# A change to a kernel

A Trainium2 kernel in Tile. Each change is traced through the code before it is run; then its result is given, and at the end why.

## The inputs

From the reference program:

~~~python
D_MODEL = 2048
BATCH = 1
SEQ = 512
DEPTH = 1
PLE_DIM = 256
A_HEADS = 16
A_KV_GROUPS = 4
A_REP = A_HEADS // A_KV_GROUPS
HEAD_DIM = 64
A_WIDTH = A_HEADS * HEAD_DIM
A_KV_WIDTH = A_KV_GROUPS * HEAD_DIM
CMP_LEN = 32
CMP_STRIDE = 16
CMP_RATIO = CMP_LEN // CMP_STRIDE
SEL_BLOCK = 64
SEL_TOP_N = 16
WINDOW = 512
Q_BLOCK = 128
FORCE_BONUS = 1000.0
B_WIDTH = D_MODEL // 2
B_GROUPS = 8
B_GROUP_DIM = B_WIDTH // B_GROUPS
B_CHUNK = 128
N_BRANCHES = 2
NEG = -1e30
EPS = 1e-6
IN_SPLITS = [A_WIDTH,
             6 * A_KV_WIDTH,
             3 * A_HEADS,
             A_WIDTH,
             2 * B_WIDTH,
             B_WIDTH,
             N_BRANCHES * D_MODEL]
IN_WIDTH = int(sum(IN_SPLITS))
SPLIT_IDX = [int(c) for c in np.cumsum(IN_SPLITS)[:-1]]
kernel_name = "hybrid_nsa_gmlp_gated_block"
_drawn_inputs = setup_inputs
def setup_inputs(seed: int = 0) -> dict:
    key = jax.random.key(seed)
    ks = jax.random.split(key, 24)
    f32 = jnp.float32
    nrm = lambda k, shape, sc: jax.random.normal(k, shape, f32) * sc
    L = DEPTH
    return {
        "x": nrm(ks[0], (BATCH, SEQ, D_MODEL), 1.0),
        "p": nrm(ks[1], (DEPTH, BATCH, SEQ, PLE_DIM), 1.0),
        "norm_g": 1.0 + nrm(ks[2], (L, D_MODEL), 0.05),
        "w_in": nrm(ks[3], (L, D_MODEL, IN_WIDTH), D_MODEL ** -0.5),
        "cmp_pe_k": nrm(ks[4], (L, CMP_LEN, HEAD_DIM), 0.1),
        "cmp_w1_k": nrm(ks[5], (L, CMP_LEN, HEAD_DIM, HEAD_DIM), (CMP_LEN * HEAD_DIM) ** -0.5),
        "cmp_w2_k": nrm(ks[6], (L, HEAD_DIM, HEAD_DIM), HEAD_DIM ** -0.5),
        "cmp_pe_v": nrm(ks[7], (L, CMP_LEN, HEAD_DIM), 0.1),
        "cmp_w1_v": nrm(ks[8], (L, CMP_LEN, HEAD_DIM, HEAD_DIM), (CMP_LEN * HEAD_DIM) ** -0.5),
        "cmp_w2_v": nrm(ks[9], (L, HEAD_DIM, HEAD_DIM), HEAD_DIM ** -0.5),
        "ln_v_g": 1.0 + nrm(ks[10], (L, B_WIDTH), 0.05),
        "ln_v_b": nrm(ks[11], (L, B_WIDTH), 0.02),
        "sgu_w": nrm(ks[12], (L, B_GROUPS, B_CHUNK, B_CHUNK), B_CHUNK ** -0.5),
        "sgu_b": 1.0 + nrm(ks[13], (L, B_GROUPS, B_CHUNK), 0.05),
        "w_up_a": nrm(ks[14], (L, A_WIDTH, D_MODEL), A_WIDTH ** -0.5),
        "w_up_b": nrm(ks[15], (L, B_WIDTH, D_MODEL), B_WIDTH ** -0.5),
        "w_out": nrm(ks[16], (L, D_MODEL, D_MODEL), D_MODEL ** -0.5),
        "w_ple": nrm(ks[17], (L, PLE_DIM, D_MODEL), PLE_DIM ** -0.5),
        "w_ple_gate": nrm(ks[18], (L, D_MODEL, D_MODEL), D_MODEL ** -0.5),
        "final_g": 1.0 + nrm(ks[19], (D_MODEL,), 0.05),
    }
def setup_inputs(seed=0):
    import zlib
    import numpy as np
    out = dict(_drawn_inputs(seed))
    spreads = {}
    factors = {'norm_g': 2.693,
     'cmp_pe_k': 8.0,
     'cmp_w1_k': 4.451,
     'cmp_w2_k': 4.421,
     'cmp_pe_v': 21.044,
     'ln_v_g': 8.0,
     'ln_v_b': 33.621,
     'sgu_b': 6.026}
    for name, (base, spread) in spreads.items():
        noise = np.random.default_rng([zlib.crc32(name.encode()), seed]).standard_normal(out[name].shape)
        drawn = base * np.exp(spread * noise) if base else spread * noise
        out[name] = __import__('jax').numpy.asarray(drawn.astype(out[name].dtype))
    for name, factor in factors.items():
        out[name] = (out[name] * factor).astype(out[name].dtype)
    return out
~~~

## The kernel

This version passes the check below. Parts that the changes do not touch are left out, as marked.

~~~python
# ... lines 1 to 6 stand in the diff
from concourse import mybir
from concourse._compat import with_exitstack
from concourse.masks import make_identity
F32 = mybir.dt.float32
F32R = mybir.dt.float32r
BF16 = mybir.dt.bfloat16
AF = mybir.ActivationFunctionType
ALU = mybir.AluOpType
AX = mybir.AxisListType
PSUM = bass.MemoryType.PSUM
P = 128
S = 512
D = 2048
TT = S // P
KT = D // P
HEADS = 16
GROUPS = 4
HD = 64
NCMP = 32
EPS = 1e-6
MASKED = -3.0e32
C_Q, C_KV, C_G, C_ZA, C_UV, C_ZB, C_M = 0, 1024, 2560, 2608, 3632, 5680, 6704
SLOPE = [float(v) for v in np.power(
    np.float32(2.0), -8.0 * np.arange(1, HEADS + 1, dtype=np.float32) / HEADS).astype(np.float32)]
class Job:
    def __init__(self, name, kind, w, c0, cols, kt, act, evac, banks=None, tail=0):
        self.name, self.kind, self.w, self.c0, self.cols, self.kt = name, kind, w, c0, cols, kt
# ... lines 34 to 40 stand in the diff
                      pe_k, w1_k, w2_k, pe_v, w1_v, w2_v, ln_g, ln_b, sgu_w, sgu_b,
                      w_up_a, w_up_b, w_out, w_ple, w_ple_gate, final_g, out):
    nc = tc.nc
    x, out = x[0], out[0]
    p = p[0, 0]
    norm_g, w_in, ln_g, ln_b, sgu_w, sgu_b = norm_g[0], w_in[0], ln_g[0], ln_b[0], sgu_w[0], sgu_b[0]
    pe_k, w1_k, w2_k, pe_v, w1_v, w2_v = pe_k[0], w1_k[0], w2_k[0], pe_v[0], w1_v[0], w2_v[0]
    w_up_a, w_up_b, w_out, w_ple, w_ple_gate = w_up_a[0], w_up_b[0], w_out[0], w_ple[0], w_ple_gate[0]
    ctx.enter_context(tc.manual_schedule())
    const = ctx.enter_context(tc.tile_pool(name="const", bufs=1))
    stream = ctx.enter_context(tc.tile_pool(name="stream", bufs=3))
    acts = ctx.enter_context(tc.tile_pool(name="acts", bufs=1))
    psum = ctx.enter_context(tc.tile_pool(name="psum", bufs=2, space=PSUM))
    def bank(kind, name):
        return psum.tile([P, 512], F32, tag=kind, name=name)
    ident = const.tile([P, P], F32, name="ident")
    make_identity(nc, ident)
# ... lines 58 to 65 left out
    ph_act = ExitStack()
    edge = ctx.enter_context(tc.tile_pool(name="edge", bufs=1, side="right"))
    edge.tile([P, 56], F32, name="pad_r")
    actp = ph_act.enter_context(tc.tile_pool(name="actp", bufs=1, side="right"))
    act_h = actp.tile([P, KT, S], F32R, name="act_h")
    act_l = actp.tile([P, KT, S], F32R, name="act_l")
    ob_h = acts.tile([P, 8, S], F32R, name="ob_h")
    ob_l = acts.tile([P, 8, S], F32R, name="ob_l")
# ... lines 74 to 79 left out
    def high(hi, src, scale=None):
        if scale is None:
            nc.scalar.copy(hi, src)
        else:
            nc.scalar.mul(hi, src, scale)
    def low(hi, lo, src, scale=None):
        if scale is None:
            nc.vector.tensor_tensor(out=lo, in0=src, in1=hi.bitcast(F32), op=ALU.subtract)
        else:
            nc.vector.scalar_tensor_tensor(out=lo, in0=src, scalar=scale, in1=hi.bitcast(F32),
                                           op0=ALU.mult, op1=ALU.subtract)
    def split(hi, lo, src, scale=None, later=False):
        high(hi, src, scale)
        if later:
            deferred.append(lambda: low(hi, lo, src, scale))
        else:
            low(hi, lo, src, scale)
    jobs, subs, loads = [], [], []
    background = deque()
    rings = {"raw": 3, "b11": 4, "b12": 4}
    ring_loads = {tag: [] for tag in rings}
    last_sub, before = [], []
    def add_load(tag, src, n, cols):
        r = ring_loads[tag]
        before.append(r[-rings[tag]] if len(r) >= rings[tag] else None)
        r.append(len(loads))
        loads.append((tag, src, n, cols))
        last_sub.append(None)
        return len(loads) - 1
    def weights(job, k, n, c0):
        return job.w[k * P:(k + n) * P, c0:c0 + job.cols].rearrange("(k p) c -> p k c", p=P)
    def add_job(job):
        jobs.append(job)
# ... lines 113 to 125 stand in the diff
                subs.append((job, p, j, ld))
            return
        first = 0
        while first < job.kt:
            n = min(job.per_load, job.kt - first)
            li = add_load("raw", weights(job, first, n, job.c0), n, job.cols)
            for k in range(first, first + n, job.per_sub):
                last_sub[li] = len(subs)
                subs.append((job, k, min(job.per_sub, first + n - k), (li, first)))
            first += n
    raw, parts = {}, {}
    state = {"loads": 0, "sum": 0, "high": 0, "low": 0, "ahead": 0, "more": 1, "pops": 2, "due": 0}
    def load_to(i):
        while state["loads"] <= min(i, len(loads) - 1):
            tag, src, n, cols = loads[state["loads"]]
            if tag == "raw":
                t = stream.tile([P, n, cols], F32, tag="raw", name="raw")
            else:
                t = quad["pool"].tile([P, n, cols], F32, tag=tag, name=tag, bufs=rings[tag])
            nc.sync.dma_start(t, src)
            raw[state["loads"]] = t
            state["loads"] += 1
    def load_next():
        while state["loads"] < len(loads):
            b = before[state["loads"]]
            if b is not None and last_sub[b] >= state["low"]:
                return
            if loads[state["loads"]][0] != "raw" and "pool" not in quad:
                return
            load_to(state["loads"])
    quad = {}
# ... lines 157 to 167 left out
        job, k, n, ld = subs[i]
# ... lines 169 to 171 left out
    def split_to(i, more=1):
        while state["high"] < len(subs):
# ... lines 174 to 184 left out
            src = source(h)
            high(hi, src)
            parts[h] = [hi, None, src]
            state["high"] += 1
        sum_to(i + 1)
        while state["low"] <= min(i, len(subs) - 1):
            job, k, n, ld = subs[state["low"]]
            pt = parts[state["low"]]
            if job.kind == "S":
                pt[1] = quad["pool"].tile([P, 2, job.cols], F32R, tag="ls", name="ls", bufs=3)
            elif k >= job.kt - job.tail:
                pt[1] = f_tiles["tl"][:, k - job.kt + job.tail:][:, :n]
            else:
                pt[1] = stream.tile([P, n, job.cols], F32R, tag="lo", name="lo")
            low(*pt)
            state["low"] += 1
            load_next()
    done = set()
    def pop():
        state["due"] += state["pops"]
        while state["due"] >= 1:
            state["due"] -= 1
            if background:
                background.popleft()()
    def gemm():
        si = 0
        for job in jobs:
# ... lines 212 to 218 stand in the diff
                    hi, lo, _ = parts.pop(si)
                    si += 1
                    b = BANK_OF[p]
                    if b not in sets:
# ... lines 223 to 229 stand in the diff
                            go = p not in "152"
                            nc.tensor.matmul(o, ah, hi[:, i], start=st, stop=False, skip_group_check=go)
                            nc.tensor.matmul(o, ah, lo[:, i], start=False, stop=False, skip_group_check=go)
# ... lines 233 to 241 stand in the diff
            if job.kind == "T":
                ps = bank("g", "ps_" + job.name)
            else:
                ps = [bank(b, f"ps_{job.name}{t}") for t, b in enumerate(job.banks)]
            k = 0
            while k < job.kt - job.tail:
                flush()
                split_to(si + state["ahead"] + (k if job.tail else 0), state["more"])
# ... lines 250 to 252 left out
                for j in range(n):
                    ah, al = job.act(k)
                    st, sp = k == 0, k == job.kt - 1
                    if job.kind == "T":
                        nc.tensor.matmul(ps, hi[:, j], ah, start=st, stop=False)
                        nc.tensor.matmul(ps, hi[:, j], al, start=False, stop=False)
                        nc.tensor.matmul(ps, lo[:, j], ah, start=False, stop=sp)
                        if not sp:
                            yield
                    else:
                        ahead = st and job is jobs[0]
                        for t in range(TT if ahead else 0):
                            nc.tensor.matmul(ps[t], ah[:, t * P:t * P + P], hi[:, j], start=True, stop=False)
                        for t in range(TT):
                            o, sl = ps[t][:, :job.cols], slice(t * P, t * P + P)
                            if not ahead:
                                nc.tensor.matmul(o, ah[:, sl], hi[:, j], start=st, stop=False)
# ... lines 270 to 296 left out
    def fill(n):
        for _ in range(n):
            next(run, None)
    def finish(name):
        while name not in done:
            next(run)
        flush()
# ... lines 304 to 311 left out
        def f(ps):
            g0, g1 = kk(b, 2 * a), kk(b, 2 * a + 1)
            lo_r, up_r = slice(0, 64), slice(64, 128)
            for dst, srow, g in ((lo_r, lo_r, g0), (up_r, up_r, g1), (up_r, lo_r, g0), (lo_r, up_r, g1)):
                nc.scalar.copy(ob_h[dst, g], ps[srow])
            for dst, srow, g in ((lo_r, lo_r, g0), (up_r, up_r, g1), (up_r, lo_r, g0), (lo_r, up_r, g1)):
                nc.vector.tensor_tensor(out=ob_l[dst, g], in0=ps[srow], in1=ob_h[srow, g].bitcast(F32),
                                        op=ALU.subtract)
        return f
    def evac_v(b):
        def f(ps):
            for t in range(TT):
                src = ps[t][:, :256].rearrange("p (g d) -> p g d", g=GROUPS)
                split(vt[:, b, t, :, 0:HD], vt[:, b, t, :, HD:], src)
                if b == 1:
                    nc.scalar.activation(gates[:, t], ps[t][:, 256:304], AF.Tanh, scale=0.5)
                    nc.vector.tensor_scalar(out=gates[:, t], in0=gates[:, t], scalar1=1.0, scalar2=0.5,
                                            op0=ALU.add, op1=ALU.mult)
# ... lines 330 to 332 left out
        def f(ps):
            for hh in range(2):
                h = 2 * ft + hh
                sc = 0.125 / SLOPE[h]
                q = mid.tile([P, S], F32R, tag="qs", name=f"qs{h}", bufs=6)
                a = slice(64 * hh, 64 * hh + 64)
                b = slice(64 - 64 * hh, 128 - 64 * hh)
                split(q[a], q[b], ps[a], sc, later=True)
                qs[h] = q
# ... lines 342 to 344 left out
    def evac_za(ft):
        def f(ps):
            halves = [slice(a, a + 256) for a in (256, 0) if (ft, a) in half_done]
            if halves:
                t = tmp_pool["p"].tile([P, S], F32, tag="zt", name="zt", bufs=tmp_pool["n"])
            else:
                t = o32[:, ft]
                half_done.update(((ft, 0), (ft, 256)))
            nc.scalar.activation(t, ps, AF.Tanh, scale=0.5)
            def gate():
                nc.vector.scalar_tensor_tensor(out=t, in0=t, scalar=1.0, in1=ps, op0=ALU.add, op1=ALU.mult)
                for sl in halves:
                    nc.gpsimd.tensor_tensor(out=o32[:, ft, sl], in0=o32[:, ft, sl], in1=t[:, sl], op=ALU.mult)
                if len(halves) == 1:
                    a = 256 - halves[0].start
                    nc.gpsimd.tensor_copy(o32[:, ft, a:a + 256], t[:, a:a + 256])
                    half_done.add((ft, a))
            deferred.append(gate)
        return f
    xs, ys = ("g", "g", "s", "s"), ("t", "t", "o", "o")
    vs_b, vw_b = ("t", "t", "s", "s"), ("o", "o", "t", "t")
    tok = {}
    def evac_c(which, a):
        def f(ps):
            th, tl = (tok[i][:, :, which] for i in "hl")
            src = ps.rearrange("p (n o e) -> p e o n", n=NCMP, o=8)
            halves = slice(0, 64), slice(64, 128)
            part = [(halves[e], halves[r], 2 * a + r, e) for r in range(2) for e in range(2)]
            for dst, srow, g, e in part:
                nc.scalar.copy(th[dst, :, g, :NCMP], src[srow, e])
            def rest():
                for dst, srow, g, e in part:
                    nc.vector.tensor_tensor(out=tl[dst, :, g, :NCMP], in0=src[srow, e],
                                            in1=th[dst, :, g, :NCMP].bitcast(F32), op=ALU.subtract)
            deferred.append(rest)
        return f
# ... lines 381 to 387 stand in the diff
    def evac_ple(cg):
        def f(ps):
            o = pl_in["out"][:, cg]
            for t in ((0, 1, 2, 3), (2, 3, 0, 1))[cg % 4 == 2]:
                if "dddd dddd aaaa adad".split()[cg][t] == "a":
                    nc.scalar.copy(o[:, t], ps[t])
                else:
                    nc.vector.tensor_copy(o[:, t], ps[t])
# ... lines 396 to 398 left out
    for cg in range(4):
        job = Job(f"pl{cg}", "N", w_ple, 512 * cg, 512, 2, lambda k: (pl_in["h"][:, k], pl_in["l"][:, k]),
                  evac_ple(cg), (xs, ys)[cg % 2])
        if cg == 0:
            job.per_load = 1
        add_job(job)
    for a in range(2):
        add_job(Job(f"kc{a}", "T", w_in, C_KV + 128 * a, 128, KT, h_act, evac_c(0, a)))
    for a in range(2):
        add_job(Job(f"vc{a}", "T", w_in, C_KV + 256 + 128 * a, 128, KT, h_act, evac_c(1, a)))
    for b, c in ((0, 512), (1, 1024)):
        for a in range(2):
            add_job(Job(f"k{b}{a}", "T", w_in, C_KV + c + 128 * a, 128, KT, h_act, evac_k(b, a)))
    add_job(Job("vs", "N", w_in, C_KV + 768, 256, KT, h_act, evac_v(0), vs_b))
    add_job(Job("vw", "N", w_in, C_KV + 1280, 304, KT, h_act, evac_v(1), vw_b))
    def q_job(ft):
        add_job(Job(f"q{ft}", "T", w_in, C_Q + 128 * ft, 128, KT, h_act, evac_q(ft)))
# ... lines 416 to 421 left out
    mix = {}
    def block(t, c):
        return slice(t * P, t * P + P), slice(c, c + 512)
# ... lines 425 to 427 left out
        def f(ps):
            for t in range(TT):
                tag, bufs = (("v", 2), ("v", 2), ("g0", 1), ("g1", 1))[t]
                o = mix["pool"].tile([P, 512], F32, tag=tag, name="u", bufs=bufs)
                nc.scalar.activation(o, ps[t], AF.Gelu_apprx_tanh)
                nc.gpsimd.dma_start(u_dram[block(t, 512 * c)], o)
# ... lines 434 to 444 left out
    def evac_quad(final):
        keep = {}
        def e(p, ps):
            if p in "156":
                tag, pool, bufs = {"1": ("s1", quad["pool"], 2), "5": ("hi", stream, 4), "6": ("lo", stream, 3)}[p]
                keep[p] = [pool.tile([P, 512], F32, tag=tag, name="keep" + p, bufs=bufs) for _ in range(2)]
                for t in range(2):
                    nc.scalar.copy(keep[p][t], ps[t])
            elif p in "372":
                other, row, c = {"3": ("6", 0, 512), "7": ("5", 2, 512), "2": ("1", 0, 0)}[p]
                for t in range(2):
                    o = keep[other][t]
                    nc.vector.tensor_tensor(out=o, in0=ps[t], in1=o, op=ALU.add)
                    later(lambda o=o, t=t: final(row + t, c, o, o))
            else:
                for t in range(2):
                    final(2 + t, 0, stream.tile([P, 512], F32, tag="hi", name="c21", bufs=4), ps[t])
        return e
    def final_vn(t, c, o, src):
        nc.scalar.activation(o, src, AF.Gelu_apprx_tanh)
        def rest():
            nc.vector.bn_stats(bst[:, t, c // 512], o)
            nc.gpsimd.dma_start(vn_dram[block(t, c)], o)
        later(rest)
    def final_zb(t, c, o, src):
        g = mix["pool"].tile([P, 512], F32, tag="v", name="g", bufs=2)
        nc.scalar.activation(g, src, AF.Tanh, scale=0.5)
        def rest():
            nc.vector.scalar_tensor_tensor(out=o, in0=g, scalar=1.0, in1=src, op0=ALU.add, op1=ALU.mult)
            nc.gpsimd.dma_start(zb_dram[block(t, c)], o)
        deferred.append(rest)
    for c in range(2):
        add_job(Job(f"u{c}", "N", w_in, C_UV + 512 * c, 512, KT, h_act, evac_u(c), (ys, xs)[c]))
# ... lines 478 to 487 stand in the diff
            nc.scalar.activation(o, src, AF.Tanh, scale=0.5)
            nc.gpsimd.dma_start(gate_dram[n][block(t, c0 + c)], o)
        return f
    for q, (c, n) in enumerate(((0, 0), (0, 1), (1024, 0), (1024, 1))):
# ... lines 492 to 514 stand in the diff
                sl = x2[:, t, 512 * cg:512 * cg + 512]
                nc.vector.tensor_tensor(out=sl, in0=sl, in1=ps[t], op=ALU.add)
        return e
# ... lines 518 to 524 stand in the diff
                                       op0=ALU.add, op1=ALU.mult)
        sl = x2[:, t, 512 * cg:512 * cg + 512]
        nc.vector.scalar_tensor_tensor(out=sl, in0=sg, scalar=0.5, in1=sl, op0=ALU.mult, op1=ALU.add)
        return sl
    def evac_ple_gate(cg):
        def e(ps):
            sg = [f_tiles["pool"].tile([P, 512], F32, tag="sg", name="sg", bufs=4) for _ in range(TT)]
            for t in range(TT):
                nc.scalar.activation(sg[t], ps[t], AF.Tanh, scale=0.5)
            def add(t):
                ple_add(cg, t, sg[t], ple_t[cg])
            def squares(t):
                sl = x2[:, t, 512 * cg:512 * cg + 512]
                nc.scalar.activation(sg[t], sl, AF.Square, accum_out=f_tiles["ss"][:, t, cg:cg + 1])
                nc.gpsimd.tensor_tensor(out=sl, in0=sl, in1=f_tiles["fg"][:, 512 * cg:512 * cg + 512], op=ALU.mult)
            for t in range(TT):
                background.append(lambda t=t: add(t))
                background.append(lambda t=t: squares(t))
        return e
    def evac_last(ps, t):
# ... lines 545 to 552 left out
        nc.vector.tensor_reduce(out=r[:, t, 0:1], in_=ss[:, t, 0:3], axis=AX.X, op=ALU.add)
# ... lines 554 to 578 left out
    for cg in range(4):
# ... lines 580 to 582 left out
    with tc.tile_pool(name="xin", bufs=4, side="right") as xin:
# ... lines 584 to 590 left out
        st = xin.tile([P, TT, 2], F32, name="st", bufs=1)
# ... lines 592 to 649 left out
        for cg in range(4):
# ... lines 651 to 663 left out
    mid = ph_ab.enter_context(tc.tile_pool(name="mid", bufs=1))
# ... lines 665 to 669 left out
    orow = ph_o.enter_context(tc.tile_pool(name="orow", bufs=1, side="right"))
    o32 = orow.tile([P, 8, S], F32, name="o32")
    b0 = mid.tile([P, S], F32, name="b0")
    c0 = mid.tile([P, TT, NCMP], F32, name="c0")
    cm = mid.tile([P, NCMP], F32, name="cm")
    nc.gpsimd.iota(b0, pattern=[[1, S]], base=-384, channel_multiplier=-1, allow_small_or_imprecise_dtypes=True)
    nc.gpsimd.affine_select(out=b0, in_=b0, pattern=[[-1, S]], compare_op=ALU.is_ge, fill=MASKED,
                            base=384, channel_multiplier=1)
    nc.gpsimd.iota(c0, pattern=[[-P, TT], [16, NCMP]], base=31, channel_multiplier=-1,
                   allow_small_or_imprecise_dtypes=True)
# ... lines 680 to 684 left out
    with tc.tile_pool(name="cmp", bufs=1) as cmp:
# ... lines 686 to 702 left out
        for n in range(2):
            b = bank("t", "ps_pe")
            nc.tensor.transpose(b[:, :NCMP], pet[n].rearrange("l i d -> l (i d)"), ident[:NCMP, :NCMP])
            src = b[:, :NCMP].rearrange("p (s o e) -> p e o s", s=2, o=8)
# ... lines 707 to 717 left out
        for m in range(16):
            o, st, sp = hid[m // 8], m % 8 == 0, m % 8 == 7
# ... lines 720 to 754 left out
    att = ph_b.enter_context(tc.tile_pool(name="att", bufs=1))
    tmp_pool.update(p=att, n=1)
# ... lines 757 to 760 left out
    slots = []
    for ft in range(8):
        slots += [(ft, 3, (0,)), (ft, 3, (1,)), (ft, 2, (0,)), (ft, 2, (1,)), (ft, 1, (0, 1)), (ft, 0, (0, 1))]
    prob, obank, oc_t, pct_t = {}, {}, {}, {}
    def scores(s):
        ft, i, br = slots[s]
        finish(f"q{ft}")
        g, n = ft // 2, (i + 1) * P
        st = att.tile([P, 2, 2, 2], F32, tag="st", name="st", bufs=6)
# ... lines 770 to 792 left out
    def weigh(s):
        ft, i, br = slots[s]
        n, nb = (i + 1) * P, len(br)
        pts, st = prob[s]
# ... lines 797 to 804 left out
        ft, i, br = slots[s]
# ... lines 806 to 815 left out
        ft, i, br = slots[s]
# ... lines 817 to 829 left out
    def values(s, bi):
        ft, i, br = slots[s]
# ... lines 832 to 837 left out
        for e, (j, k) in enumerate(bl[bi]):
            w = vt[:, br[j], k, g]
            first = br[j] == 0 and bi == 0 and e == 0
# ... lines 841 to 845 left out
    def fold(ft, hf):
# ... lines 847 to 854 left out
        def add():
# ... lines 856 to 865 left out
        for ft in (2 * g, 2 * g + 1):
# ... lines 867 to 875 left out
    def cmp_softmax(g):
# ... lines 877 to 880 left out
        st = att.tile([P, 2, TT, 4], F32, tag="cst", name="cst", bufs=2)
# ... lines 882 to 893 left out
    def cmp_weigh(g):
        c, st = pct_t["c"]
# ... lines 896 to 925 left out
    for s in range(n + 3):
        events = []
        if s < n:
            ft, j = slots[s][0], s % 6
            events.append((scores, s))
        if 1 <= s <= n:
            events.append((weigh, s - 1))
# ... lines 933 to 935 left out
        if s < n:
            if ft % 2 == 1 and ft < 7 and j == 3:
                events.append((cmp_keys, (ft + 1) // 2))
            if ft % 2 == 1 and ft < 7 and j == 5:
                events.append((cmp_scores, (ft + 1) // 2))
            if ft % 2 == 0 and ft > 0 and j in (1, 2, 4):
                events.append(({1: cmp_softmax, 2: cmp_weigh, 4: cmp_transpose}[j], ft // 2))
            if j == (3 if ft % 2 else 5):
                events.append((cmp_values, ft))
        events += tq[1:] + vq[1:]
        share = per_period / sum(e[0] not in off_pe for e in events)
        for e in events:
            if e[0] not in off_pe:
                flush()
            e[0](*e[1:])
            if e[0] not in off_pe:
                credit += share
                fill(int(credit))
                credit -= int(credit)
    finish("za7")
    flush()
# ... lines 957 to 967 stand in the diff
        h11, l11, h21, l21 = (a[:, k1, t] for t in (lo_t, hi_t) for a in (act_h, act_l))
        h12, l12, h22, l22 = (a[:, k2, t] for t in (lo_t, hi_t) for a in (act_h, act_l))
        w = {}
        def op(a, b, f):
            nc.vector.tensor_tensor(out=w["t"], in0=a.bitcast(F32) if a is not None else w["t"],
                                    in1=b.bitcast(F32) if b is not None else w["t"], op=f)
        def first():
            w["t"] = quad["pool"].tile([P, 2, 256], F32, tag="s1", name="sum", bufs=2)
            op(h21, h22, ALU.add)
            op(None, l21, ALU.add)
        def s1():
            op(None, l22, ALU.add)
            split(ob_h[:, k1, lo_t], ob_h[:, k1, hi_t], w["t"])
        def s2():
            op(None, h11, ALU.subtract)
            op(None, l11, ALU.subtract)
# ... lines 984 to 995 stand in the diff
            op(None, l11, ALU.add)
        def s3_high():
            op(None, l21, ALU.subtract)
            w["o"] = quad["pool"].tile([P, 2, S], F32R, tag="ls", name="stage", bufs=3)
            high(w["o"][:, :, lo_t], w["t"])
        def s3_low():
# ... lines 1002 to 1012 stand in the diff
    nc.sync.dma_start(bn, sgu_b)
    nc.gpsimd.memset(tri, 1.0)
    nc.gpsimd.affine_select(out=tri, in_=tri, pattern=[[1, P]], compare_op=ALU.is_ge, fill=0.0,
                            base=0, channel_multiplier=-1)
    fill(16)
    for hf in range(2):
        b = bank("s", "ps_w")
        for j in range(4):
# ... lines 1021 to 1026 stand in the diff
    nc.vector.tensor_copy(sgu_bt, b[:, :8])
    while background:
        fill(1)
    ph_o.close()
# ... lines 1031 to 1038 stand in the diff
        nc.gpsimd.dma_start(a[:, 0:8, 256:512], s3_dram[:, i])
    finish("zb")
    ln = {}
    def aggregate():
        for t in range(TT):
            nc.vector.bn_aggr(mv[:, t], bst[:, t])
        nc.scalar.activation(sd, mv[:, :, 1], AF.Sqrt, bias=eps_t)
        nc.vector.reciprocal(sd, sd)
    def ln_rows(c):
        for tag, src in (("g0", ln_g), ("g1", ln_b)):
            ln[tag] = mix["pool"].tile([P, 512], F32, tag=tag, name="l" + tag)
            nc.gpsimd.dma_start(ln[tag], bass.AP(tensor=src.tensor, offset=src.offset + 512 * c, ap=[[0, P], [1, 512]]))
    def ln_load(t, c):
        ln[t, c] = mix["pool"].tile([P, 512], F32, tag="v", name="v", bufs=2)
        nc.gpsimd.dma_start(ln[t, c], vn_dram[block(t, c * 512)])
    def ln_affine(t, c):
        v = ln.pop((t, c))
        nc.vector.scalar_tensor_tensor(out=v, in0=v, scalar=mv[:, t, 0:1], in1=ln["g0"], op0=ALU.subtract, op1=ALU.mult)
        nc.vector.scalar_tensor_tensor(out=v, in0=v, scalar=sd[:, t:t + 1], in1=ln["g1"], op0=ALU.mult, op1=ALU.add)
        nc.gpsimd.dma_start(vl_dram[block(t, c * 512)], v)
    def nothing():
        pass
    def group(g):
        w = {}
        cols = slice(g * P, g * P + P)
        def grab(name, src, tag, bufs):
            w[name] = mix["pool"].tile([P, TT, P], F32, tag=tag, name="mix_" + name, bufs=bufs)
            nc.gpsimd.dma_start(w[name], src[:, cols].rearrange("(t p) c -> p t c", p=P))
        def first():
            grab("v", vl_dram, "v", 2)
            grab("u", u_dram, "g0", 1)
            w["w"] = mix["pool"].tile([P, P], F32, tag="w", name="mix_w")
            nc.gpsimd.dma_start(w["w"], ws_dram[:, g])
        def second():
            grab("z", zb_dram, "g1", 1)
        def spatial():
# ... lines 1075 to 1077 left out
            def gate():
                u, z = (w[n].rearrange("p t c -> p (t c)") for n in "uz")
                nc.vector.scalar_tensor_tensor(out=u, in0=b, scalar=sgu_bt[:, g:g + 1], in1=u, op0=ALU.add, op1=ALU.mult)
                nc.vector.tensor_tensor(out=u, in0=u, in1=z, op=ALU.mult)
            deferred.append(gate)
        def turn():
            b = bank(quad["spare"], "ps_ob")
            for t in range(TT):
                nc.tensor.transpose(b[:, t * P:t * P + P], w["u"][:, t], ident)
            def store():
                h, l = (mix["pool"].tile([P, S], F32R, tag="v", name="ob" + n, bufs=2) for n in "hl")
                split(h, l, b, 0.5)
                for i, o in enumerate((h, l)):
                    nc.gpsimd.dma_start(ob_dram[:, i, g], o)
            deferred.append(store)
        return [first, second] + 4 * [nothing] + [spatial, nothing, nothing, turn]
    background.append(aggregate)
    for c in range(2):
        background.append(lambda c=c: ln_rows(c))
        todo = [lambda t=t, c=c: ln_load(t, c) for t in range(2)]
        for t in range(TT):
            todo += [lambda t=t, c=c: ln_affine(t, c), nothing]
            if t < 2:
                todo.append(lambda t=t, c=c: ln_load(t + 2, c))
        background.extend(todo)
    for g in range(8):
        background.extend(group(g))
    state["pops"] = 1
# ... lines 1106 to 1156 stand in the diff
    for t in range(TT):
        nc.gpsimd.dma_start(x2[:, t], x[t * P:t * P + P])
    free_banks = {0: "to", 1: "gs", 2: "to", 3: "gs"}
    for cg in range(4):
        finish(f"wo{cg}")
        if cg == 3:
            ph_act.close()
            fq = f_tiles["pool"] = ctx.enter_context(tc.tile_pool(name="fq", bufs=2))
            fg = f_tiles["fg"] = fq.tile([P, D], F32, name="fg", bufs=1)
            nc.gpsimd.dma_start(fg, bass.AP(tensor=final_g.tensor, offset=final_g.offset, ap=[[0, P], [1, D]]))
# ... lines 1167 to 1171 left out
            state["pops"] = 1
        fill(6)
        for j in (0, 2):
            pair = [bank(free_banks[cg][i], "ps_x2") for i in range(2)]
            for i, b in enumerate(pair):
                for t in range(TT):
                    k = 4 * cg + j + i
                    nc.tensor.transpose(b[:, t * P:t * P + P], x2[:, t, k * P:k * P + P], ident)
            for i, b in enumerate(pair):
                h, l = x2_act(4 * cg + j + i)
                split(h, l, b)
            fill(8 if cg < 3 else 16)
    finish("pg3")
# ... lines 1185 to 1187 left out
def kernel(**inputs):
# ... lines 1189 to 1192 left out
    for name in _INS:
        a = np.ascontiguousarray(inputs[name])
        arrays[f"in_{name}_dram"] = a
        args.append(nc.dram_tensor(f"in_{name}_dram", a.shape, mybir.dt.from_np(a.dtype), kind="ExternalInput").ap())
    for i, (shape, dtype) in enumerate(_OUTS):
        dt = mybir.dt.from_np(np.dtype(dtype))
        args.append(nc.dram_tensor(f"out_{i}_dram", shape, dt, kind="ExternalOutput").ap())
# ... lines 1200 to 1203 left out
~~~

## The check

Each version is built for the chip and then run in the instruction-level simulator with its race detector on. The run must end, and the outputs must be finite and agree with the reference within bounds. A version can fail by a data race, a semaphore race, a deadlock, NaN or inf, wrong values, a read of memory that it has not written, or a refusal by the build. The simulator fills memory that was never written with NaN and refuses most reads of bytes that still belong to an earlier tile. Tile gives a tile its slot at its first write; tiles of one tag take their slots in the order in which the code first writes them, while other ready work may be reordered; a deadlock over slots is found when the kernel is built.

## Change 1, to the kernel above

~~~diff
--- before.py
+++ after.py
@@ -1,6 +1,7 @@
 import math
 from collections import deque
 from contextlib import ExitStack
+from itertools import zip_longest
 import numpy as np
 import concourse.bass as bass
 import concourse.tile as tile
@@ -34,7 +35,8 @@
         self.act, self.evac, self.banks, self.tail = act, evac, banks, tail
         self.per_sub = max(1, 512 // cols)
         self.per_load = 2 * self.per_sub
-PRODUCTS = [(p, j) for pair in ("15", "63", "7", "24") for j in range(4) for p in pair]
+def products(kt):
+    return [(p, j) for pair in ("15", "63", "7", "24") for j in range(kt // 4) for p in pair]
 BANK_OF = {"1": 0, "6": 0, "7": 0, "4": 0, "5": 1, "3": 1, "2": 2}
 @with_exitstack
 def kernel_body(ctx: ExitStack, tc: tile.TileContext, x, p, norm_g, w_in,
@@ -113,13 +115,13 @@
         if job.kind == "S":
             half, c2 = job.kt // 2, job.c0 + job.cols
             ld = {}
-            for j in range(4):
+            for j in range(half // 2):
                 for tag, c in (("b11", job.c0), ("b12", c2)):
                     ld[tag, j] = add_load(tag, weights(job, 2 * j, 2, c), 2, job.cols)
             for tag, c in (("b22", c2), ("b21", job.c0)):
-                for j in range(4):
+                for j in range(half // 2):
                     ld[tag, j] = add_load("raw", weights(job, half + 2 * j, 2, c), 2, job.cols)
-            for p, j in PRODUCTS:
+            for p, j in products(job.kt):
                 last = {"7": ("b11",), "4": ("b12", "b21"), "3": ("b22",)}.get(p, ())
                 for tag in last:
                     last_sub[ld[tag, j]] = len(subs)
@@ -212,7 +214,8 @@
             if job.kind == "S":
                 sets = {}
                 quad["spare"] = {"o": "g", "g": "o"}[job.banks[0]]
-                for p, j in PRODUCTS:
+                half = job.kt // 2
+                for p, j in products(job.kt):
                     flush()
                     split_to(si + state["ahead"])
                     pop()
@@ -223,7 +226,7 @@
                         sets[b] = [bank(job.banks[b], f"ps_{job.name}{b}{t}") for t in range(2)]
                     for i in range(2):
                         k = 2 * j + i
-                        st, sp = k == 0 and p in "152", k == 7
+                        st, sp = k == 0 and p in "152", k == half - 1
                         for t in range(2):
                             o = sets[b][t]
                             ah, al = job.act(p, k, t)
@@ -233,9 +236,9 @@
                             nc.tensor.matmul(o, al, hi[:, i], start=False, stop=sp, skip_group_check=go)
                             if not (i and t):
                                 yield
-                    if j == 3:
+                    if k == half - 1:
                         job.evac(p, sets[b])
-                    if (p, j) == ("4", 3):
+                    if p == "4" and k == half - 1:
                         done.add(job.name)
                     yield
                 continue
@@ -381,7 +384,7 @@
     pl_in, ple_t = {}, {}
     dram = ctx.enter_context(tc.tile_pool(name="dram", bufs=1, space=bass.MemoryType.DRAM))
     spill = dram.tile([S, D], F32, name="spill")
-    oa_dram = dram.tile([P, 2, 8, S], F32R, name="oa_d")
+    oa_dram = dram.tile([P, 7, 2, 4, 256], F32R, name="oa_d")
     ob_dram = dram.tile([P, 2, 8, S], F32R, name="ob_d")
     s3_dram = dram.tile([P, 2, 8, 256], F32R, name="s3_d")
     ws_dram = dram.tile([P, 8, P], F32, name="ws_d")
@@ -478,10 +481,11 @@
     for i, (n, c, final) in enumerate((("vn", C_UV + 1024, final_vn), ("zb", C_ZB, final_zb))):
         add_job(Job(n, "S", w_in, c, 512, KT, part_act, evac_quad(final), (("o", "t", "s"), ("g", "t", "s"))[i]))
     ob2 = {}
-    def oa_act(k):
+    def ob_act(k):
         return ob_h[:, k], ob_l[:, k]
-    def ob_act(k):
-        return ob2["h"][:, k], ob2["l"][:, k]
+    oa_slot = {}
+    def oa_act(p, k, t):
+        return (oa_slot[p][:, i, k, t * P:t * P + P] for i in range(2))
     gate_dram = [dram.tile([S, D], F32, name=f"gate{n}") for n in range(2)]
     def final_gate(n, c0):
         def f(t, c, o, src):
@@ -492,23 +496,33 @@
         add_job(Job(f"m{q}", "S", w_in, C_M + D * n + c, 512, KT, part_act, evac_quad(final_gate(n, c)),
                     (("o", "t", "s"), ("g", "t", "s"))[q % 2]))
     up_tiles = {}
-    def load_gate(n, cg):
-        t = up_tiles[n, cg] = up_tiles["pool"].tile([P, TT, 512], F32, tag="gate", name="gate", bufs=4)
-        nc.gpsimd.dma_start(t, gate_dram[n][:, 512 * cg:512 * cg + 512].rearrange("(t p) c -> p t c", p=P))
-    def evac_up(n, cg):
+    up_a_dram = dram.tile([S, D], F32, name="up_a")
+    def final_up_a(c0):
+        def f(t, c, o, src):
+            if o is not src:
+                nc.scalar.copy(o, src)
+            nc.gpsimd.dma_start(up_a_dram[block(t, c0 + c)], o)
+        return f
+    def load_gates(cg):
+        for n, src in enumerate((*gate_dram, up_a_dram)):
+            t = up_tiles[n, cg] = up_tiles["pool"].tile([P, TT, 512], F32, tag="gate", name="gate", bufs=6)
+            nc.gpsimd.dma_start(t, src[:, 512 * cg:512 * cg + 512].rearrange("(t p) c -> p t c", p=P))
+    def gate_a(cg, t):
+        o = up_tiles[2, cg][:, t]
+        nc.vector.scalar_tensor_tensor(out=o, in0=up_tiles[0, cg][:, t], scalar=1.0, in1=o, op0=ALU.add, op1=ALU.mult)
+    def evac_up(cg):
         def e(ps):
-            g = up_tiles[n, cg]
+            g = up_tiles[1, cg]
             for t in range(TT):
                 nc.vector.scalar_tensor_tensor(out=g[:, t], in0=g[:, t], scalar=1.0, in1=ps[t],
                                                op0=ALU.add, op1=ALU.mult)
-                if n == 1:
-                    m = up_tiles[0, cg]
-                    nc.gpsimd.tensor_tensor(out=m[:, t], in0=m[:, t], in1=g[:, t], op=ALU.add)
+                nc.gpsimd.tensor_tensor(out=g[:, t], in0=g[:, t], in1=up_tiles[2, cg][:, t], op=ALU.add)
         return e
-    for i, s in enumerate("a0 a1 b0 b1 a2 a3 b2 b3".split()):
-        n, cg = "ab".index(s[0]), int(s[1])
-        add_job(Job("u" + s, "N", (w_up_a, w_up_b)[n], 512 * cg, 512, 8, (oa_act, ob_act)[n], evac_up(n, cg),
-                    (ys, xs)[i % 2]))
+    for i in range(2):
+        add_job(Job(f"ua{i}", "S", w_up_a, 1024 * i, 512, 8, oa_act, evac_quad(final_up_a(1024 * i)),
+                    (("o", "t", "s"), ("g", "t", "s"))[i]))
+    for cg in range(4):
+        add_job(Job(f"ub{cg}", "N", w_up_b, 512 * cg, 512, 8, ob_act, evac_up(cg), (ys, xs)[cg % 2]))
     def evac_out(cg):
         def e(ps):
             for t in range(TT):
@@ -518,7 +532,7 @@
     for cg in range(4):
         add_job(Job(f"wo{cg}", "N", w_out, 512 * cg, 512, KT, h_act, evac_out(cg), (ys, xs)[cg % 2]))
     def x2_act(k):
-        return oa_act(k) if k < 8 else ob_act(k - 8)
+        return ob_act(k) if k < 8 else (ob2["h"][:, k - 8], ob2["l"][:, k - 8])
     f_tiles = {}
     def ple_add(cg, t, sg, ple):
         nc.vector.scalar_tensor_tensor(out=sg, in0=sg, scalar=1.0, in1=ple[:, t],
@@ -957,11 +971,30 @@
     ph_ab.close()
     ph_q = ExitStack()
     quad["pool"] = ph_q.enter_context(tc.tile_pool(name="quad", bufs=1))
-    mix["pool"] = ph_q.enter_context(tc.tile_pool(name="mix", bufs=1))
-    def store_oa(ft):
-        o = quad["pool"].tile([P, 2, S], F32R, tag="ls", name="oa", bufs=3)
-        split(o[:, 0], o[:, 1], o32[:, ft], 0.5)
-        nc.gpsimd.dma_start(oa_dram[:, :, ft], o)
+    ph_mix = ExitStack()
+    mix["pool"] = ph_mix.enter_context(tc.tile_pool(name="mix", bufs=1))
+    def oa_chunk(c):
+        f1, f2 = o32[:, c], o32[:, c + 4]
+        lo_t, hi_t = slice(0, 256), slice(256, 512)
+        w = {}
+        def put(src, i, n):
+            o = quad["pool"].tile([P, 2, S], F32R, tag="hs", name="oa", bufs=3)[:, :, :256 * n]
+            split(o[:, 0], o[:, 1], src, 0.5)
+            for j in range(n):
+                nc.gpsimd.dma_start(oa_dram[:, i + j, :, c], o[:, :, 256 * j:256 * j + 256])
+        def sums(i, j, x, y, z, op):
+            nc.vector.tensor_tensor(out=w["t"][:, i], in0=x, in1=y, op=op)
+            nc.vector.tensor_tensor(out=w["t"][:, j], in0=z[0], in1=z[1], op=ALU.subtract)
+        def sums_12():
+            t = w["t"] = quad["pool"].tile([P, 4, 256], F32, tag="ls", name="oas", bufs=3)
+            sums(0, 1, f1[:, hi_t], f2[:, hi_t], (t[:, 0], f1[:, lo_t]), ALU.add)
+        def sums_43():
+            t = w["t"]
+            sums(2, 3, f2[:, lo_t], t[:, 1], (f1[:, lo_t], f1[:, hi_t]), ALU.subtract)
+        def pair(i):
+            return w["t"][:, i:i + 2].rearrange("p o t -> p (o t)")
+        return [sums_12, lambda: put(pair(0), 1, 2), sums_43, lambda: put(pair(2), 3, 2),
+                lambda: put(f2, 5, 2), lambda: put(f1[:, lo_t], 0, 1)]
     def sum_chunk(c):
         lo_t, hi_t = slice(0, 256), slice(256, 512)
         k1, k2 = slice(2 * c, 2 * c + 2), slice(2 * c + 8, 2 * c + 10)
@@ -984,12 +1017,6 @@
             high(ob_l[:, k1, lo_t], w["t"])
         def s2_low():
             low(ob_l[:, k1, lo_t], ob_l[:, k1, hi_t], w["t"])
-        def s4():
-            op(h12, None, ALU.subtract)
-            op(None, l12, ALU.add)
-            high(quad["s4"][:, k1, lo_t], w["t"])
-        def s4_low():
-            low(quad["s4"][:, k1, lo_t], quad["s4"][:, k1, hi_t], w["t"])
         def s3():
             w["t"] = quad["pool"].tile([P, 2, 256], F32, tag="s1", name="sum", bufs=2)
             op(h11, h21, ALU.subtract)
@@ -1002,11 +1029,25 @@
             low(w["o"][:, :, lo_t], w["o"][:, :, hi_t], w["t"])
             for i, t in enumerate((lo_t, hi_t)):
                 nc.gpsimd.dma_start(s3_dram[:, i, k1], w["o"][:, :, t])
-        return [first, s1, s2, s2_low, s4, s4_low, s3, s3_high, s3_low]
-    for ft in range(8):
-        background.append(lambda ft=ft: store_oa(ft))
-    state["pops"] = 1
-    wn, ws = (quad["pool"].tile([P, 8, P], F32, tag="hs", name=n, bufs=3) for n in ("wn", "ws"))
+        return [first, s1, s2, s2_low, s3, s3_high, s3_low]
+    def s4_chunk(c):
+        k1, k2 = slice(2 * c, 2 * c + 2), slice(2 * c + 8, 2 * c + 10)
+        lo_t, hi_t = slice(0, 256), slice(256, 512)
+        w = {}
+        def first():
+            t = w["t"] = quad["pool"].tile([P, 2, 256], F32, tag="s1", name="sum", bufs=2)
+            h12, l12, h, l = (a.bitcast(F32) for a in (act_h[:, k2, lo_t], act_l[:, k2, lo_t],
+                                                       ob_l[:, k1, lo_t], ob_l[:, k1, hi_t]))
+            nc.vector.tensor_tensor(out=t, in0=h12, in1=h, op=ALU.subtract)
+            nc.vector.tensor_tensor(out=t, in0=t, in1=l, op=ALU.subtract)
+            nc.vector.tensor_tensor(out=t, in0=t, in1=l12, op=ALU.add)
+        def second():
+            split(quad["s4"][:, k1, lo_t], quad["s4"][:, k1, hi_t], w["t"])
+        return [first, second]
+    for pair in zip_longest(*([f for c in range(4) for f in g(c)] for g in (oa_chunk, sum_chunk))):
+        background.extend(f for f in pair if f)
+    state["pops"] = 2
+    wn, ws = (quad["pool"].tile([P, 8, P], F32, tag="ls", name=n, bufs=3) for n in ("wn", "ws"))
     tri = mix["pool"].tile([P, P], F32, tag="v", name="tri", bufs=2)
     bn = mix["pool"].tile([8, P], F32, tag="v", name="bn", bufs=2)
     nc.sync.dma_start(wn, sgu_w.rearrange("g t s -> t g s"))
@@ -1021,6 +1062,7 @@
             nc.tensor.transpose(b[:, j * P:j * P + P], wn[:, 4 * hf + j], ident)
         nc.vector.tensor_tensor(out=ws[:, 4 * hf:4 * hf + 4], in0=b.rearrange("p (g t) -> p g t", g=4),
                                 in1=tri.unsqueeze(1).to_broadcast([P, 4, P]), op=ALU.mult)
+        fill(4)
     nc.gpsimd.dma_start(ws_dram, ws)
     b = bank("s", "ps_b")
     nc.tensor.transpose(b[:, :8], bn, ident[:8, :8])
@@ -1031,8 +1073,7 @@
     ph_s4 = ExitStack()
     quad["s4"] = ph_s4.enter_context(tc.tile_pool(name="s4p", bufs=1, side="right")).tile([P, 8, S], F32R, name="s4")
     for c in range(4):
-        background.extend(sum_chunk(c))
-    state["pops"] = 1.6
+        background.extend(s4_chunk(c))
     finish("u1")
     assert not background
     for i, a in enumerate((act_h, act_l)):
@@ -1106,51 +1147,64 @@
     for q in range(3):
         finish(f"m{q}")
     fill(4 * 8)
-    nc.gpsimd.dma_start(ob_h, oa_dram[:, 0])
+    def load_oa(i, t):
+        t = t.rearrange("p a s -> p (a s)").rearrange("p (o h k s) -> p o h k s", h=2, k=4, s=256)
+        n = t.shape[1]
+        nc.gpsimd.dma_start(t, oa_dram[:, i:i + n])
+        oa_slot.update((p, t[:, j]) for j, p in enumerate("1563724"[i:i + n]))
+    load_oa(0, ob_h)
     fill(4 * 8)
-    nc.gpsimd.dma_start(ob_l, oa_dram[:, 1])
+    load_oa(2, ob_l)
+    load_oa(4, quad["s4"])
     finish("m3")
     assert not background
-    state["pops"] = 2
+    ph_mix.close()
+    ph_7 = ExitStack()
+    load_oa(6, ph_7.enter_context(tc.tile_pool(name="oa7", bufs=1)).tile([P, 4, S], F32R, name="oa7"))
+    finish("ua0")
+    fill(4 * 4)
+    nc.gpsimd.dma_start(ob_h, ob_dram[:, 0])
+    fill(4 * 4)
+    nc.gpsimd.dma_start(ob_l, ob_dram[:, 1])
+    finish("ua1")
+    ph_7.close()
     ph_q.close()
     ph_s4.close()
     obp = ctx.enter_context(tc.tile_pool(name="obp", bufs=1))
     fp = ctx.enter_context(tc.tile_pool(name="fp", bufs=1))
     f_tiles["ss"] = fp.tile([P, TT, 4], F32, name="ss")
-    for n, i in enumerate("hl"):
+    for i in "hl":
         ob2[i] = obp.tile([P, 8, S], F32R, name="ob2" + i)
     ph_up = ExitStack()
     up_tiles["pool"] = ph_up.enter_context(tc.tile_pool(name="gatep", bufs=1))
-    load_gate(0, 0)
-    load_gate(0, 1)
-    for n, i in enumerate("hl"):
-        nc.gpsimd.dma_start(ob2[i], ob_dram[:, n])
-    load_gate(1, 0)
-    load_gate(1, 1)
+    state["pops"] = 1
+    for cg in range(2):
+        load_gates(cg)
+    background.extend(4 * [nothing])
+    def gate_up_a(cg):
+        background.extend(lambda t=t: gate_a(cg, t) for t in range(TT))
     def turn_merged(cg, banks, n):
         for j in (0, 2):
             pair = [bank(banks[i], "ps_m") for i in range(2)]
             for i, b in enumerate(pair):
                 for t in range(TT):
                     c = (j + i) * P
-                    nc.tensor.transpose(b[:, t * P:t * P + P], up_tiles[0, cg][:, t, c:c + P], ident)
+                    nc.tensor.transpose(b[:, t * P:t * P + P], up_tiles[1, cg][:, t, c:c + P], ident)
             for i, b in enumerate(pair):
                 k = 4 * cg + j + i
                 split(act_h[:, k], act_l[:, k], b, 0.5)
             fill(n)
-    for a in (0, 2):
-        finish(f"ub{a}")
+    gate_up_a(0)
+    for cg in range(4):
+        finish(f"ub{cg}")
+        assert not background
+        if cg < 3:
+            gate_up_a(cg + 1)
         fill(10)
-        turn_merged(a, "to", 6)
-        if a == 0:
-            load_gate(0, 2)
-            load_gate(1, 2)
-        finish(f"ub{a + 1}")
-        fill(10)
-        turn_merged(a + 1, "gs", 6)
-        if a == 0:
-            load_gate(0, 3)
-            load_gate(1, 3)
+        turn_merged(cg, ("to", "gs")[cg % 2], 6)
+        if cg < 2:
+            load_gates(cg + 2)
+    state["pops"] = 2
     ph_up.close()
     mp = ctx.enter_context(tc.tile_pool(name="mp", bufs=1))
     x2 = mp.tile([P, TT, D], F32, name="x2")
~~~

### Trace

1. Hunks in order.
 - Import of `zip_longest`.
 - `PRODUCTS` becomes `products(kt)`, with `kt // 4` values of j.
 - `add_job`, kind S: loop bounds `half // 2`.
 - `gemm`, kind S: `k == half - 1` replaces 7 and 3.
 - `oa_dram` becomes `[P, 7, 2, 4, 256]`.
 - `oa_act(p, k, t)` reads `oa_slot`; `ob_act` reads `ob_h`/`ob_l`.
 - Up projection: two S jobs `ua0`, `ua1` through `up_a_dram`, four N jobs `ub*`, tag "gate" with 6 bufs.
 - `x2_act`: first half `ob_h`/`ob_l`, second half `ob2`.
 - `oa_chunk` replaces `store_oa`; `ph_mix` is split from `ph_q`.
 - `s4` moves into `s4_chunk`; `wn`, `ws` move to tag "ls", the oa stores to "hs".
 - `fill(4)` in the `ps_w` loop; pops become 2.
 - Tail: `load_oa`, pool `oa7`, `ob_dram` loads, new merge loop.

2. Products. For kt=16, `products` gives four j and `half - 1` is 7: the old behaviour. For kt=8, j is 0 and 1, k runs 0..3, and `half - 1` is 3, reached at j=1. Loads: b11 and b12 take chunks 0..3, b22 and b21 chunks 4..7. Each product's `sp` falls on k=3, and `start` on k=0 of "1", "5", "2". This closes.

3. Operand slots. With A11=f1 low, A12=f2 low, A21=f1 high, A22=f2 high: `sums_12` gives t0=A21+A22 and t1=t0−A11. `sums_43` gives t2=A12−t1 and t3=A11−A21. The puts send t0,t1 to indices 1,2; t2,t3 to 3,4; f2 to 5,6; A11 to 0. The string "1563724" names those 1, 5, 6, 3, 7, 2, 4. `sum_chunk` and `s4_chunk` use the same S1..S4. `evac_quad` agrees: "1"+"2" is C11, and "6" with bank 1 ("5"+"3") is C12. This closes.

4. Shapes. `put` slices a `[P,2,512]` tile to `256 * n`. Each DMA is `[P,2,256]` into `oa_dram[:, i + j, :, c]`, c below 4. `load_oa` views 4096 elements as n=2 of 2048, and `oa7` (2048) as n=1, matching `oa_dram[:, i:i + n]`. `oa_slot[p][:, i, k, ...]` is `[P,128]`, and the generator unpacks to two. F32R goes to F32R, and a float32r destination always casts; these DMAs are issued from GpSimd, which may cast. Each partition's bytes are one run.

5. Are B sums made in place spoilt by the shorter jobs? The source code is left out. If T1, T2, T3, T4 reuse one tile, the index distances for kt=8 are: "5"→"6" 2j+1 to 4+2j, 3; "6"→"7" 4−j, at least 3; "7"→"4" 3+j, at least 3. In the S call `more` is 1 and `sum_to(i + 1)` precedes the low for i. If the high loop keeps to `more`, sums run at most to i+1, with lows recorded below i. A clash needs distance 2 or less with a low pending at i or later, so 3 is enough. The high loop's bound is unseen.

6. Background counts. Old `turn_merged` did 10+6+6 fills inside one 8-k job and then `finish` of that job, so an N job has more than 22 steps: four per k. The new list has 24 oa items and 28 sum items, zipped, two per pop: 26 pops. Then 8 s4 items take 4 pops, 30 in all. `u0` and `u1` offer 32 k's; the old lists needed 8 + 23 = 31 at one pop per k. `assert not background` after `u1` holds.

7. Tag "ls", 3 bufs. Does `ws` with `wn`, an `oas` and a `stage` make four? `fill(16)` is four k's: zip indices 0..3. oas0 starts at 0 and is last read at 3 by `put(pair(2), 3, 2)`. Then `ws` is first written, live with `wn`. The next `fill(4)` takes index 4, with no ls tile. stage0 comes at index 5, after the last read of `wn`. Shifted by one, the live set is wn, ws, stage0: three. Later, oas3 (18..21) and stage2 (19..20) make two. No cycle.

8. `o32` and `s4`. All `put` reads of `o32` are recorded before `while background` ends, and then `ph_o.close()`. `s4_chunk` reads `ob_l[:, k1, lo_t]` and `hi_t`, written by `s2` and `s2_low` for all four c by then, and the A12 part of `act_h`/`act_l`. The s3 reload touches `0:8, 256:512` only, and follows `finish("u1")`. h12−S2h−S2l+l12 is the old value up to split rounding.

9. Reloads during m3. After m2, 32 steps are 8 sub-products: "1","5" for four j. Then `ob_h` (S1) is overwritten. Another 32 cover "6","3", then `ob_l` (S2) and `quad["s4"]` (S4) go. In `ua1` a product pair is 4 sub-products, 16 steps: `fill(4 * 4)` ends "15" and frees `ob_h`; the next ends "63" and frees `ob_l`. Slots 4 and 5 (products 7, 2) stay in `s4`, product 4 in `oa7`, until `finish("ua1")`. Every index matches.

10. Pools. `ph_mix.close()` follows `finish("m3")`, whose final `flush()` runs deferred stores, and the assert. Mix holds v 2×2048, g0 2048, g1 2048, w 512: 8704 bytes. `oa7` takes 8192, so it fits. `ph_7` closes before `ph_q`, last in first out. Later, `obp` 32 KiB and gates 48 KiB make 80 KiB plus a small `fp`, where quad (at least b11 16, b12 16, hs 12, ls 12, s1 4 = 60), mix 8.5 and s4 16, 84.5 KiB, stood before. The margin is about 4.5 KiB = 4608 bytes, against `ss` at 64 bytes plus any unprinted fp tiles.

11. `up_a_dram` read before written? `evac_quad` for "4" calls `final` at once: a ScalarE copy from PSUM to the stream tile, then the DMA. "2" is queued by `later`, whose body is left out. If it used `background`, two items at one pop each would have broken the old assert after m3, so the deferred list is indicated. It is flushed at (4,1) or in `finish("ua1")`, before `load_gates(0)`. Each of the 4×4 row-column blocks is stored.

12. Merge loop. Background starts as four `nothing` and four `gate_a`: 8 items, pops 1, 8 k's in `ub0`, so the assert holds and gating precedes `evac_up(0)`. Later jobs have 4 items for 8 k's. Six gate slots hold cg 0 and 1; `load_gates(2)` follows the transposes of cg 0. Result: (1+g1)·ub + (1+g0)·ua in `up_tiles[1, cg]`, which `turn_merged` reads. GpSimd touches only SBUF there, as the Trainium skill's PSUM page demands. PSUM: `ub0` on t,o, turned on "to" while `ub1` uses g,s.

13. `x2_act` writes `ob_h`/`ob_l` during wo jobs, after `ub3`'s last read; `ob2` is written by `split` before pg reads it. The ob2 DMA was removed with its readers.

14. The riskiest access is `load_oa` into `ob_h`, `ob_l` and `s4` inside m3, closed by the 32-step fills in step 9. Remaining risk lies in the unseen source lines (step 5) and the narrow space (step 10). No fault was found, so the forecast is a pass.

Verdict before the run: it passes the check (chance of passing: 80 in 100).

### Result

The version passed the check. It also gave the right result on a Trainium2 chip.

## Why change 1 passed

A near version deadlocked:

~~~text
DeadlockException: Deadlock detected!
Tile oa_5878 (needed by I-5879, InstActivation from kernel.py::86) is waiting for a slot of tag 'b11' of pool 'quad' (bufs=4); all of that tag's slots are held by b11_5862, b11_5866, b11_5870, b11_5874.
Tile raw_5921 (needed by I-5922, InstDMACopy from kernel.py::147) is waiting for a slot of tag 'raw' (without tag= or offset=, a tile's tag is its name) of pool 'stream' (bufs=3); all of that tag's slots are held by raw_5763, raw_5810, raw_5860.
If the tiles on a line above must be live at the same time, raise bufs= for their tag or give some of them another tag.
  line 1254, in kernel: with tile.TileContext(nc) as tc:
~~~

From that version to this one:

~~~diff
--- before.py
+++ after.py
@@ -979,5 +979,5 @@
         w = {}
         def put(src, i, n):
-            o = quad["pool"].tile([P, 2, S], F32R, tag="b11", name="oa", bufs=rings["b11"])[:, :, :256 * n]
+            o = quad["pool"].tile([P, 2, S], F32R, tag="hs", name="oa", bufs=3)[:, :, :256 * n]
             split(o[:, 0], o[:, 1], src, 0.5)
             for j in range(n):
@@ -1048,5 +1048,5 @@
         background.extend(f for f in pair if f)
     state["pops"] = 2
-    wn, ws = (quad["pool"].tile([P, 8, P], F32, tag="hs", name=n, bufs=3) for n in ("wn", "ws"))
+    wn, ws = (quad["pool"].tile([P, 8, P], F32, tag="ls", name=n, bufs=3) for n in ("wn", "ws"))
     tri = mix["pool"].tile([P, P], F32, tag="v", name="tri", bufs=2)
     bn = mix["pool"].tile([8, P], F32, tag="v", name="bn", bufs=2)
~~~

The place most likely to break is the new `oa` staging tile, because it borrows a tag that already has users. In the near version it took `tag="b11"`. `load_next` prefetches weights into that ring, and its guard `before` counts only earlier loads, never an `oa` tile.

Within `u1`, while `oa` puts are still in `background`, the `raw` guard lets the loads run on to the four `b11` chunks of `vn`. The message shows those four holding all slots while `oa_5878` waits in an activation, the `nc.scalar.mul` in `high` (`put` passes the scale 0.5). The four are freed only by `vn` work that comes later in the code. That work stands behind the waiting activation, so nothing can free a slot. `raw_5921`, likely a `vn` b22 load, is stuck as well, likely because splits that free `raw` follow on the same engine.

The passing line is `tag="hs", name="oa", bufs=3`. No load in `load_to` uses `hs`, so prefetch cannot fill it. `wn` and `ws` moved to `ls` to leave `hs` free. The lines that allocate `hs` for S jobs are left out.

The deciding rule: a tile waits until a slot of its tag is free, as the message says, and if, in the order that `tc.manual_schedule()` fixes, the releases of all of that tag's slots stand behind the waiting instruction, none of them is ever freed.

The trace in hindsight. No single step decided it: steps 6 to 9 closed the counts and reload order, and these recount correctly (26 + 4 pops, 32 and 16 steps). Step 7 counted `ls` only; no step counted the live tiles of `hs`, the tag that `oa` now uses, or asked whether a prefetched load could share a tag with `oa`.

One phrase is false. Step 4, "Each partition's bytes are one run": true of `load_oa`, but each `put` store writes two runs of 1024 bytes per partition in `oa_dram`, which is harmless.

Steps 5, 10 and 11 rested on left-out lines (the split loop, unseen `fp` tiles, `later`). The pass settles these doubts for this version: sums not spoilt, space sufficient, stores recorded in time.

To carry over. When a change puts a staging tile into a tag that a weight prefetch also fills, check whether the prefetch guard counts that tile and whether the holders of the slots are freed by work placed after it.
